# Rebalancing the HGRN2 gate, the Mamba row scaling and the HGRN2 score mask between ScalarE and VectorE

A Trainium2 kernel in raw Bass, reviewed for correctness before it was run.

## The reference

~~~python
import math
import jax, jax.numpy as jnp
from jax import lax
import numpy as np
D_MODEL = 2048
BATCH = 1
SEQ = 256
DEPTH = 2
D_MIX = D_MODEL
RET_HEADS = 4
RET_DIM = D_MIX // 4
RET_HEAD_DIM = RET_DIM // RET_HEADS
RET_CHUNK = 128
ROPE_BASE = 10000.0
HG_HEADS = 4
HG_DIM = D_MIX // 4
HG_HEAD_DIM = HG_DIM // HG_HEADS
HG_CHUNK = 64
M_DIM = D_MIX - RET_DIM - HG_DIM
M_HEAD_DIM = 64
M_HEADS = M_DIM // M_HEAD_DIM
M_GROUPS = 2
M_STATE = 128
M_CONV = 4
M_CHUNK = 128
M_CONV_DIM = M_DIM + 2 * M_GROUPS * M_STATE
D_FF = 4 * D_MODEL
DEEPNORM_ALPHA = (2 * DEPTH) ** 0.25
DEEPNORM_BETA = (8 * DEPTH) ** -0.25
LN_EPS = 1e-5
RMS_EPS = 1e-6
N_ADA = 6
IN_SPLITS = (RET_DIM, RET_DIM, RET_DIM, RET_DIM,
             HG_DIM, HG_DIM, HG_DIM, HG_DIM,
             M_DIM, M_CONV_DIM, M_HEADS)
IN_COLS = 4 * RET_DIM + 4 * HG_DIM + M_DIM + M_CONV_DIM + M_HEADS
kernel_name = "hymba_style_ret_hgrn2_ssd_deepnorm_adaln"
def layer_norm(x, g, b):
    xf = x.astype(jnp.float32)
    mu = jnp.mean(xf, axis=-1, keepdims=True)
    var = jnp.mean(jnp.square(xf - mu), axis=-1, keepdims=True)
    return ((xf - mu) * lax.rsqrt(var + LN_EPS) * g + b).astype(x.dtype)
def rms_norm(x):
    xf = x.astype(jnp.float32)
    return xf * lax.rsqrt(jnp.mean(jnp.square(xf), axis=-1, keepdims=True) + RMS_EPS)
def rotary(positions):
    inv_freq = 1.0 / (ROPE_BASE ** jnp.linspace(0.0, 1.0, RET_HEAD_DIM // 2, dtype=jnp.float32))
    ang = positions[..., None].astype(jnp.float32) * inv_freq
    return jnp.cos(ang)[:, :, None, :], jnp.sin(ang)[:, :, None, :]
def apply_rotary(t, cos, sin):
    half = t.shape[-1] // 2
    t1, t2 = t[..., :half], t[..., half:]
    return jnp.concatenate([t1 * cos - t2 * sin, t1 * sin + t2 * cos], axis=-1)
def chunked_scalar_decay(q, k, v, log_a, chunk):
    b, l, h, n = q.shape
    p = v.shape[-1]
    nc = l // chunk
    q = q.reshape(b, nc, chunk, h, n)
    k = k.reshape(b, nc, chunk, h, n)
    v = v.reshape(b, nc, chunk, h, p)
    cum = jnp.cumsum(log_a.astype(jnp.float32).reshape(b, nc, chunk, h), axis=2)
    mask = jnp.tril(jnp.ones((chunk, chunk), bool))[None, None, :, :, None]
    seg = cum[:, :, :, None, :] - cum[:, :, None, :, :]
    decay = jnp.exp(jnp.where(mask, seg, -jnp.inf))
    scores = jnp.einsum('bcihn,bcjhn->bcijh', q, k) * decay
    y_intra = jnp.einsum('bcijh,bcjhp->bcihp', scores, v)
    k_end = k * jnp.exp(cum[:, :, -1:, :] - cum)[..., None]
    states = jnp.einsum('bcjhn,bcjhp->bchnp', k_end, v)
    chunk_decay = jnp.exp(cum[:, :, -1, :])
    def step(s, inp):
        st, dc = inp
        return dc[..., None, None] * s + st, s
    s0 = jnp.zeros((b, h, n, p), jnp.float32)
    _, s_prev = lax.scan(step, s0, (jnp.moveaxis(states, 1, 0), jnp.moveaxis(chunk_decay, 1, 0)))
    s_prev = jnp.moveaxis(s_prev, 0, 1)
    y_inter = jnp.einsum('bcihn,bchnp->bcihp', q * jnp.exp(cum)[..., None], s_prev)
    return (y_intra + y_inter).reshape(b, l, h, p)
def chunked_vector_decay(q, k, v, log_f, chunk):
    b, l, h, dk = q.shape
    dv = v.shape[-1]
    nc = l // chunk
    def to_chunks(t):
        return jnp.moveaxis(t.reshape(b, nc, chunk, *t.shape[2:]), 1, 0)
    mask = jnp.tril(jnp.ones((chunk, chunk), bool))[None, :, :, None, None]
    def step(state, inp):
        qc, kc, vc, gc = inp
        cum = jnp.cumsum(gc, axis=1)
        rel = jnp.exp(jnp.where(mask, cum[:, :, None] - cum[:, None], -jnp.inf))
        scores = jnp.einsum('bihd,bjhd,bijhd->bijh', qc, kc, rel)
        y = (jnp.einsum('bijh,bjhv->bihv', scores, vc)
             + jnp.einsum('bihd,bhdv->bihv', qc * jnp.exp(cum), state))
        total = cum[:, -1]
        state = (jnp.exp(total)[..., None] * state
                 + jnp.einsum('bjhd,bjhv->bhdv', kc * jnp.exp(total[:, None] - cum), vc))
        return state, y
    s0 = jnp.zeros((b, h, dk, dv), jnp.float32)
    _, y = lax.scan(step, s0, (to_chunks(q), to_chunks(k), to_chunks(v),
                               to_chunks(log_f.astype(jnp.float32))))
    return jnp.moveaxis(y, 0, 1).reshape(b, l, h, dv)
def retention(q, k, v, g, positions):
    b, l, _ = q.shape
    q = q.reshape(b, l, RET_HEADS, RET_HEAD_DIM)
    k = k.reshape(b, l, RET_HEADS, RET_HEAD_DIM)
    v = v.reshape(b, l, RET_HEADS, RET_HEAD_DIM)
    cos, sin = rotary(positions)
    q = apply_rotary(q, cos, sin)
    k = apply_rotary(k, cos, sin) * (RET_HEAD_DIM ** -0.5)
    log_gamma = jnp.log(1.0 - jnp.exp2(-5.0 - jnp.arange(RET_HEADS, dtype=jnp.float32)))
    log_a = jnp.broadcast_to(log_gamma, (b, l, RET_HEADS))
    o = rms_norm(chunked_scalar_decay(q, k, v, log_a, RET_CHUNK))
    return jax.nn.silu(g.astype(jnp.float32)) * o.reshape(b, l, RET_DIM)
def hgrn2(q, f_raw, i, g, lb, norm_w):
    b, l, _ = q.shape
    f = lb + (1.0 - lb) * jax.nn.sigmoid(f_raw.astype(jnp.float32))
    log_f = jnp.log(f)
    k = 1.0 - f
    shp = (b, l, HG_HEADS, HG_HEAD_DIM)
    o = chunked_vector_decay(q.reshape(shp), k.reshape(shp), i.reshape(shp), log_f.reshape(shp), HG_CHUNK)
    o = rms_norm(o).reshape(b, l, HG_DIM) * norm_w
    return o * jax.nn.silu(g.astype(jnp.float32))
def causal_conv(u, w, bias):
    out = lax.conv_general_dilated(u, w.astype(u.dtype)[:, None, :], window_strides=(1,),
                                   padding=[(M_CONV - 1, 0)],
                                   dimension_numbers=('NWC', 'WIO', 'NWC'),
                                   feature_group_count=u.shape[-1])
    return out + bias
def mamba2(z, xbc, dt_raw, conv_w, conv_b, dt_bias, a_log, d_skip, norm_w):
    b, l, _ = z.shape
    xbc = jax.nn.silu(causal_conv(xbc, conv_w, conv_b))
    xs, bm, cm = jnp.split(xbc, [M_DIM, M_DIM + M_GROUPS * M_STATE], axis=-1)
    xs = xs.reshape(b, l, M_HEADS, M_HEAD_DIM)
    rep = M_HEADS // M_GROUPS
    bm = jnp.repeat(bm.reshape(b, l, M_GROUPS, M_STATE), rep, axis=2)
    cm = jnp.repeat(cm.reshape(b, l, M_GROUPS, M_STATE), rep, axis=2)
    dt = jax.nn.softplus(dt_raw.astype(jnp.float32) + dt_bias)
    a = -jnp.exp(a_log.astype(jnp.float32))
    y = chunked_scalar_decay(cm, bm, xs * dt[..., None], dt * a, M_CHUNK)
    y = y + xs * d_skip[:, None]
    y = y.reshape(b, l, M_DIM) * jax.nn.silu(z.astype(jnp.float32))
    y = rms_norm(y.reshape(b, l, M_GROUPS, M_DIM // M_GROUPS)).reshape(b, l, M_DIM)
    return y * norm_w
def hybrid_mixer(h, positions, lb, w_in, w_out, hg_norm_w, conv_w, conv_b, dt_bias, a_log, d_skip, m_norm_w):
    proj = h @ w_in
    idx = [int(s) for s in np.cumsum(IN_SPLITS)[:-1]]
    rq, rk, rv, rg, hq, hf, hi, hg, mz, mxbc, mdt = jnp.split(proj, idx, axis=-1)
    o_ret = retention(rq, rk, rv, rg, positions)
    o_hg = hgrn2(hq, hf, hi, hg, lb, hg_norm_w)
    o_m = mamba2(mz, mxbc, mdt, conv_w, conv_b, dt_bias, a_log, d_skip, m_norm_w)
    o = jnp.concatenate([o_ret, o_hg, o_m], axis=-1).astype(h.dtype)
    return o @ w_out
def setup_inputs(seed: int = 0) -> dict:
    key = jax.random.key(seed)
    ks = jax.random.split(key, 20)
    f32 = jnp.float32
    nrm = lambda k, shp, s: jax.random.normal(k, shp, f32) * s
    dt0 = jnp.exp(jax.random.uniform(ks[12], (DEPTH, M_HEADS), f32, math.log(1e-3), math.log(1e-1)))
    return {
        "x": nrm(ks[0], (BATCH, SEQ, D_MODEL), 1.0),
        "c": nrm(ks[1], (BATCH, D_MODEL), 1.0),
        "positions": jnp.tile(jnp.arange(SEQ, dtype=jnp.int32)[None], (BATCH, 1)),
        "lb_logits": nrm(ks[2], (DEPTH, HG_DIM), 0.1),
        "w_in": nrm(ks[3], (DEPTH, D_MODEL, IN_COLS), D_MODEL ** -0.5),
        "w_out": nrm(ks[4], (DEPTH, D_MIX, D_MODEL), D_MIX ** -0.5 * DEEPNORM_BETA),
        "w_ada": nrm(ks[5], (DEPTH, D_MODEL, N_ADA * D_MODEL), 0.3 * D_MODEL ** -0.5),
        "b_ada": nrm(ks[6], (DEPTH, N_ADA * D_MODEL), 0.02),
        "ln_g": 1.0 + nrm(ks[7], (DEPTH, 2, D_MODEL), 0.02),
        "ln_b": nrm(ks[8], (DEPTH, 2, D_MODEL), 0.02),
        "hg_norm_w": 1.0 + nrm(ks[9], (DEPTH, HG_DIM), 0.02),
        "m_conv_w": nrm(ks[10], (DEPTH, M_CONV, M_CONV_DIM), M_CONV ** -0.5),
        "m_conv_b": nrm(ks[11], (DEPTH, M_CONV_DIM), 0.02),
        "m_dt_bias": dt0 + jnp.log(-jnp.expm1(-dt0)),
        "m_a_log": jnp.log(jax.random.uniform(ks[13], (DEPTH, M_HEADS), f32, 1.0, 16.0)),
        "m_d": 1.0 + nrm(ks[14], (DEPTH, M_HEADS), 0.02),
        "m_norm_w": 1.0 + nrm(ks[15], (DEPTH, M_DIM), 0.02),
        "w1": nrm(ks[16], (DEPTH, D_MODEL, D_FF), D_MODEL ** -0.5),
        "w2": nrm(ks[17], (DEPTH, D_FF, D_MODEL), D_FF ** -0.5 * DEEPNORM_BETA),
    }
def reference(x, c, positions, lb_logits, w_in, w_out, w_ada, b_ada, ln_g, ln_b, hg_norm_w,
              m_conv_w, m_conv_b, m_dt_bias, m_a_log, m_d, m_norm_w, w1, w2):
    p = jax.nn.softmax(lb_logits.astype(jnp.float32), axis=0)
    lbs = jnp.cumsum(p, axis=0) - p[0]
    cond = jax.nn.silu(c)
    for l in range(DEPTH):
        ada = (cond @ w_ada[l] + b_ada[l])[:, None, :]
        sh_m, sc_m, g_m, sh_f, sc_f, g_f = jnp.split(ada, N_ADA, axis=-1)
        h = x * (1.0 + sc_m) + sh_m
        y = hybrid_mixer(h, positions, lbs[l], w_in[l], w_out[l], hg_norm_w[l], m_conv_w[l],
                         m_conv_b[l], m_dt_bias[l], m_a_log[l], m_d[l], m_norm_w[l])
        x = layer_norm(DEEPNORM_ALPHA * x + (1.0 + g_m) * y, ln_g[l, 0], ln_b[l, 0])
        h = x * (1.0 + sc_f) + sh_f
        y = jnp.square(jax.nn.relu(h @ w1[l])) @ w2[l]
        x = layer_norm(DEEPNORM_ALPHA * x + (1.0 + g_f) * y, ln_g[l, 1], ln_b[l, 1])
    return x
_drawn_inputs = setup_inputs
def setup_inputs(seed=0):
    import zlib
    import numpy as np
    out = dict(_drawn_inputs(seed))
    spreads = {}
    factors = {'lb_logits': 5.962, 'hg_norm_w': 8.0, 'm_conv_b': 5.687, 'm_d': 8.0, 'm_norm_w': 7.327}
    for name, (base, spread) in spreads.items():
        noise = np.random.default_rng([zlib.crc32(name.encode()), seed]).standard_normal(out[name].shape)
        drawn = base * np.exp(spread * noise) if base else spread * noise
        out[name] = __import__('jax').numpy.asarray(drawn.astype(out[name].dtype))
    for name, factor in factors.items():
        out[name] = (out[name] * factor).astype(out[name].dtype)
    return out
~~~

## The kernel before

This version passed the check below.

Parts that the change does not touch are left out, as marked.

~~~python
import math
from contextlib import ExitStack
import numpy as np
import concourse.bass as bass
from concourse import mybir
ALU = mybir.AluOpType
ACT = mybir.ActivationFunctionType
AX = mybir.AxisListType
F32 = mybir.dt.float32
F32R = mybir.dt.float32r
BF16 = mybir.dt.bfloat16
I32 = mybir.dt.int32
ds = bass.ds
P = 128
D = 2048
SEQ = 256
DEPTH = 2
KT = D // P
DFF = 4 * D
IN_COLS = 6672
UW = 1024
RAW_SLOTS, W_SLOTS, ADR_SLOTS = 9, 6, 3
PRO_SLOTS = 16
AHEAD = 4
ADA_LAG = 5
NPASS = 25
NUNIT = NPASS * KT
FF0 = 9
TAIL, LAST_TAIL = 4, 6
H_AT = {0: 0, 1: 1, 2: 2, 4: 3, 6: 4, 8: 5, 10: 6, 12: 7}
RES_AT = {4: (0, 0), 5: (0, 1), 7: (1, 0), 8: (1, 1), 10: (2, 0), 11: (2, 1), 14: (3, 0), 15: (3, 1)}
BY_POOL = [[], []]
GROUPS = 4
ALPHA = (2 * DEPTH) ** 0.25
LN_EPS, RMS_EPS = 1e-5, 1e-6
ADA_SEQ = [0, 1, 2, 3, 6, 7, 8, 9, 4, 5, 10, 11, 12, 13, 14, 15, 18, 19, 20, 21, 16, 17, 22, 23]
ADA_POS = {q: s for s, q in enumerate(ADA_SEQ)}
ADA_PLAN = [[(6, 0, 18), (7, 19, 34), (8, 35, 50), (9, 75, 92), (4, 93, 106), (5, 107, 134),
# ... lines 39 to 41 left out
ADA_AT = [{}, {}]
ADA_DUE = [{due: q for q, _, due in plan} for plan in ADA_PLAN]
# ... lines 44 to 48 left out
OUT_ORDER = [4, 5, 6, 7, 0, 1, 2, 3] + list(range(8, 16))
TWO_PI = 2 * math.pi
# ... lines 51 to 53 left out
MAGIC = 1.5 * 2.0 ** 23
K_ID, K_TRI, K_DG = 0, 128, 128 + 384
K_KEEP = K_DG + 1024
K_ML = K_KEEP
K_LM, K_FREQ = K_ML + 9 * 128, K_ML + 9 * 128 + 1024
K_ALL = K_FREQ + 64
T_C, T_HGW, T_CB, T_MNW, T_CW, T_LB, T_LNG, T_LNB = 192, 208, 216, 240, 256, 352, 360, 408
# ... lines 61 to 84 left out
def hybrid_trunk(nc, x, c, positions, lb_logits, w_in, w_out, w_ada, b_ada, ln_g, ln_b, hg_norm_w,
                 m_conv_w, m_conv_b, m_dt_bias, m_a_log, m_d, m_norm_w, w1, w2, consts, out):
    with ExitStack() as ctx:
        place = {"at": (nc.sbuf_base + 63) // 64 * 64}
        def sb(name, shape, dt=F32, at=None):
            size = int(np.prod(shape[1:])) * (2 if dt == BF16 else 4)
            if at is None:
# ... lines 92 to 96 left out
        X = sb("X", [P, 2, D])
        DIAG = sb("DIAG", [P, P], at=place["at"])
        HT = sb("HT", [P, KT, 2, SEQ], F32R)
# ... lines 100 to 105 left out
        RAW = sb("RAW", [P, RAW_SLOTS, UW])
        WL = sb("WL", [P, RAW_SLOTS, UW], F32R, at=raw_at)
        WH = sb("WH", [P, W_SLOTS, UW], F32R)
        ADR = sb("ADR", [P, ADR_SLOTS, UW])
        ACC = sb("ACC", [P, UW])
        K = sb("K", [P, K_KEEP])
        MLR = sb("MLR", [P, 9 * P], F32R)
        LM = sb("LM", [P, 8 * P], BF16)
        COS = sb("COS", [P, 2, 64])
        SIN = sb("SIN", [P, 2, 64])
        PT = sb("PT", [P, 456])
        ADA = sb("ADA", [P, DEPTH * 96])
        CT = sb("CT", [P, KT])
        LBT = sb("LBT", [P, DEPTH * 4])
        OML = sb("OML", [P, DEPTH * 4])
        MD = sb("MD", [P, DEPTH * 16])
        DTB = sb("DTB", [16, DEPTH])
        NA = sb("NA", [16, DEPTH])
        SC = sb("SC", [P, 2, KT])
        SH = sb("SH", [P, 2, KT])
        IDR = sb("IDR", [16, 16], F32R)
# ... lines 127 to 135 left out
        BN = sb("BN", [P, 2, 4, 6])
        MV = sb("MV", [P, 2, 2])
        NMR = sb("NMR", [P, 2])
        EPS = sb("EPS", [P, 1])
        RV = sb("RV", [P, 8])
        RR = sb("RR", [P, 8])
        RA = sb("RA", [P, 8])
        SSQ = sb("SSQ", [P, 8])
        DTC = sb("DTC", [P, 2, 2, 16])
        CROSSK = sb("CROSSK", [P, P])
        IDLE = sb("IDLE", [P, 4])
        TOTAL = sb("TOTAL", [P, 8])
        ACT_IDLE = sb("ACT_IDLE", [P, 1])
        SM = sb("SM", [P, P])
        SX = sb("SX", [P, P])
        w_at = place["at"]
        KB = 1024
        def W(name, kb, shape, dt=F32):
            return sb(name, shape, dt, at=w_at + kb * KB)
        XS = W("XS", 0, [P, 2, 1024])
        QT = W("QT", 8, [P, 4, SEQ])
        KTt = W("KTt", 12, [P, 4, SEQ])
        LF = W("LF", 16, [P, 2, 512])
        LFh = W("LFh", 16, [P, 2, 512], F32R)
        LFl = W("LFl", 4, [P, 2, 512], F32R)
        V = W("V", 20, [P, 2, 512])
        SG = W("SG", 24, [P, 2, 512])
        MS = W("MS", 28, [P, 8, P])
# ... lines 164 to 167 left out
        E, EQ = E2[:, 0], EQ2[:, 0]
        U = sb("U", [P, 8, SEQ], at=t2h_at + 8 * KB)
        CV = sb("CV", [P, 8, SEQ], at=t2l_at + 8 * KB)
        XD = sb("XD", [P, 2, 1024], at=t2h_at + 8 * KB)
        BU = W("BU", 4, [P, 4, SEQ])
        DTR = W("DTR", 1, [16, SEQ])
        BC = W("BC", 8, [P, 4, SEQ])
        CB2 = W("CB2", 12, [P, 4, SEQ])
        SB = W("SB", 12, [P, 2, 384])
        DTW = [sb(f"DTW{i}", [16, SEQ], at=w_at + (28 + i) * KB) for i in range(4)]
        CUM = sb("CUM", [16, SEQ], at=t2l_at + 14 * KB)
        CUMh = sb("CUMh", [16, SEQ], F32R, at=t2h_at)
        CUMl = sb("CUMl", [16, SEQ], F32R, at=t2h_at + 1 * KB)
        DTT = sb("DTT", [16, SEQ], at=t2l_at + 15 * KB)
        MW = sb("MW", [P, 2, 2, 384], at=t2l_at + 8 * KB)
        QK = W("QK", 20, [P, 2, 1024])
# ... lines 184 to 186 left out
        RSG = W("RSG", 12, [P, 2, 512])
        RQT = sb("RQT", [P, 4, SEQ], at=t2h_at + 8 * KB)
        RKT = sb("RKT", [P, 4, SEQ], at=t2h_at + 12 * KB)
        SR = sb("SR", [P, 4, 384], at=t2l_at + 8 * KB)
        RO = W("RO", 28, [P, 2, 512])
        ZS = W("ZS", 20, [P, 2, 1024])
        JUNK = W("JUNK", 24, [P, 8, P])
        TX = W("TX", 0, [P, 4, SEQ])
        TM = {1: W("TM1", 20, [P, 4, SEQ]), 2: W("TM2", 8, [P, 4, SEQ])}
        TM[3] = TM[2]
        HJ = W("HJ", 0, [P, P])
        LNG = W("LNG", 8, [P, D])
        GB = W("GB", 16, [P, D])
        LNB = W("LNB", 24, [P, D])
        Y4 = W("Y4", 0, [P, 4, 512])
        FS, SQ = Y4[:, 0:2, :], Y4[:, 2:4, :]
        PACC = [[ACC, W("ACC2", 24, [P, UW])], [W("ACC3", 28, [P, UW]), W("ACC4", 4, [P, UW])]]
        RAW2 = sb("RAW2", [P, PRO_SLOTS - RAW_SLOTS, UW], at=t2h_at)
        ST = W("ST", 0, [P, 4, P])
        CS = W("CS", 3, [KT, P])
        LMs = W("LMs", 8, [P, 1024])
        FREQ = W("FREQ", 12, [P, 64])
        POSI = sb("POSI", [P, 2], I32, at=w_at + 13 * KB)
        POSF = W("POSF", 14, [P, 2])
        ANG = W("ANG", 16, [P, 2, 64])
        RND = W("RND", 17, [P, 2, 64])
        S2 = W("S2", 18, [P, 2, 64])
        E16 = W("E16", 19, [P, KT])
        LX = W("LX", 20, [P, 8])
        LMX = W("LMX", 21, [P, 4])
        AL = W("AL", 22, [16, DEPTH])
        PS = ctx.enter_context(nc.psum_tensor("PS", [P, 8, 512], F32))
        PB = [PS[:, i, :] for i in range(8)]
        class Signal:
            def __init__(self, name, per=0, first=0):
                self.sem = ctx.enter_context(nc.semaphore(name))
# ... lines 223 to 353 left out
        HG_O = [(2, 8), (2, 11), (2, 14), (3, 4), (3, 8), (3, 11), (3, 14), (4, 4)]
        CONV = [(3, 4), (3, 5), (3, 7), (3, 8), (3, 10), (3, 11), (3, 13), (3, 14)]
        HG_EARLY = (1, 5)
        M_CUM, M_ARG = [3, 4, 5, 6, 7, 8, 10, 11], [4, 5, 6, 7, 8, 9, 11, 12]
        M_MUL, M_Y = [5, 6, 7, 8, 9, 10, 12, 13], [6, 7, 8, 9, 11, 12, 13, 14]
# ... lines 359 to 468 left out
        def _(pool):
            link = Order(pool, order["pool"])
            pool.memset(EPS[:, :], LN_EPS)
            pool.memset(RV[:, :], 1.0)
            pool.memset(RR[:, :], 1.0).then_inc(unit_done.sem, W_SLOTS)
            pool.memset(IDLE[:, :], 0.0)
            pool.memset(SSQ[:, :], 1.0).then_inc(ada_mac.sem, 2)
# ... lines 476 to 497 left out
            for layer in range(DEPTH):
                for p in range(FF0):
                    for kt in range(KT):
                        at, n = (p, kt), p * KT + kt
                        if p in (2, 3) and kt in HG_X1:
# ... lines 503 to 505 left out
                            if i == 0:
                                pool.wait_ge(hg_k.sem, hg_k.at(layer, 1))
                            kk = KTt[:, h, t * P:(t + 1) * P]
                            pool.tensor_tensor(E2[:, i % 2, 0:7, :], E2[:, i % 2, 0:7, :],
# ... lines 510 to 546 left out
        def _(act):
# ... lines 548 to 569 left out
            act.wait_ge(pro_cT.sem, 1)
            act.activation(E16[:, :], PB[0][:, 0:KT], ACT.Exp, scale=-1.0).then_inc(pro_act.sem, 1)
            for dst, src in loads:
                act.dma_start(dst, src, allow_slow_non_contiguous=True).then_inc(pro_in.sem, 16)
            act.wait_ge(pro_T.sem, 1)
            act.activation(PT[:, :], PB[1][:, 0:456], ACT.Copy).then_inc(pro_pt.sem, 1)
            act.wait_ge(pro_in.sem, 16 * 6)
            act.activation(AL[:, :], AL[:, :], ACT.Exp).then_inc(pro_act.sem, 1)
# ... lines 578 to 580 left out
            act.activation(SIN[:, :, :], ANG[:, :, :], ACT.Sin).then_inc(pro_act.sem, 1)
            act.activation(S2[:, :, :], ANG[:, :, :], ACT.Sin, scale=0.5).then_inc(pro_act.sem, 1)
            def hi_split(layer, n):
                w, k = unit_width(n), raw_slot(layer, n)
                act.wait_ge(raw_in[k].sem, raw_landed(layer, n))
                act.wait_ge(unit_done.sem, unit_done.at(layer, n + 1) - W_SLOTS)
                act.activation(WH[:, wh_slot(layer, n), 0:w], RAW[:, k, 0:w], ACT.Copy).then_inc(hi_done.sem, 1)
            def t_out(tt_, src, k, dst, hi_sig, scale, bias):
                for j in range(2):
                    s = scale[:, j:j + 1] if scale is not None else 1.0
                    b = bias[:, j:j + 1] if bias is not None else 0.0
                    cols = src[:, j * SEQ:(j + 1) * SEQ]
                    act.activation(tt_[:, (k + j) % 4, :], cols, ACT.Identity, bias=b, scale=s)
                    act.activation(dst[:, j, :], cols, ACT.Identity, bias=b, scale=s).then_inc(hi_sig.sem, 1)
            def h_tiles(layer, s, b):
                if b == 0:
# ... lines 597 to 599 left out
                for j in range(2):
# ... lines 601 to 604 left out
                    bias, scale = SH[:, s, kt:kt + 1], SC[:, s, kt:kt + 1]
                    act.activation(HTh[:, kt, :], cols, ACT.Identity, bias=bias, scale=scale).then_inc(hT_hi.sem, 1)
                    if kt >= 4:
                        act.wait_ge(hT_ready.sem, hT_ready.at(layer, 16 * s + kt - 3))
                    act.activation(TX[:, kt % 4, :], cols, ACT.Identity, bias=bias, scale=scale
                                   ).then_inc(hT_tx.sem, 1)
            def t2_chunk(layer, which, p, banks, kt0, count0, weights=None):
                act.wait_ge(t2_T.sem, t2_T.at(layer, which))
                for i, b in enumerate(banks):
# ... lines 614 to 621 left out
            def ln_sqrt(count, r0, r1):
                act.wait_ge(rs_in.sem, count)
                act.activation(RA[:, r0:r1], MV[:, r0:r1, 1], ACT.Sqrt, bias=EPS[:, 0:1]).then_inc(rs_act.sem, 1)
            def scale_ln(layer, s):
                act.wait_ge(ln_gb_in.sem, ln_gb_in.at(layer, 32 * (s + 1)))
                act.activation(LNG[:, :], LNG[:, :], ACT.Copy, scale=ALPHA)
                act.activation(LNB[:, :], LNB[:, :], ACT.Copy, scale=ALPHA).then_inc(ln_scaled.sem, 1)
            def next_split(layer, n):
                if n < NUNIT:
# ... lines 631 to 644 left out
            def evacuate(layer, p):
# ... lines 646 to 669 left out
                else:
                    for r, h in halves:
                        ins = act.activation(ZS[:, r, h * 512:(h + 1) * 512], bank(6, 2 * r + h)[:, :], ACT.Silu)
                ins.then_inc(set_free.sem, 1)
            def conv_tap3(layer, p, src, dst, first, count):
                act.wait_ge(set_free.sem, set_free.at(layer, p + 1))
                for j in range(count):
                    t = first + j
                    act.activation(dst[:, j, :], src[:, j, :], ACT.Identity, bias=cCB[:, t:t + 1],
                                   scale=cCW[:, 3, t:t + 1]).then_inc(cv_in.sem, 1)
            def hg_out(layer, i, p):
                h, t = divmod(i, 2)
# ... lines 682 to 692 left out
            for layer in range(DEPTH):
                for p in range(FF0):
                    for kt in range(KT):
                        n = p * KT + kt
                        if W_SLOTS <= n + AHEAD < FF0 * KT + 2:
                            hi_split(layer, n + AHEAD)
                        at = (p, kt)
                        if p == 0 and kt % 2 == 0 and kt < 14:
                            h_tiles(layer, 0, kt // 2 + 1)
                        if at == (1, 3) and layer == 0:
                            for r in range(2):
                                act.activation(X[:, r, :], X[:, r, :], ACT.Copy, scale=ALPHA)
                        if at == (8, 6):
                            scale_ln(layer, 0)
                        if at == (1, 1) and layer == 0:
                            act.wait_ge(pro_lm.sem, 1)
                        if kt == 1 and 1 <= p <= 7:
                            evacuate(layer, p - 1)
                        if at == (1, 4):
                            act.wait_ge(hg_f.sem, hg_f.at(layer, 4))
                            act.activation(E[:, :, :], EQ[:, :, :], ACT.Ln).then_inc(hg_lnf.sem, 1)
                        if at == (1, 9):
                            act.wait_ge(hg_logT.sem, hg_logT.at(layer, 1))
                            act.activation(LFh[:, 0, :], work(1, 0)[:, :], ACT.Copy)
                            act.activation(LFh[:, 1, :], work(1, 1)[:, :], ACT.Copy).then_inc(hg_log.sem, 1)
                        if p in (2, 3) and kt in HG_X1:
                            i = (p - 2) * 4 + HG_X1.index(kt)
                            act.wait_ge(hg_x.sem, hg_x.at(layer, i + 1))
                            if i >= 2:
                                act.wait_ge(hg_s.sem, hg_s.at(layer, i - 1))
                            if i >= 2 and i % 2 == 0:
                                act.wait_ge(hg_ek.sem, hg_ek.at(layer, i))
                            act.activation(E2[:, i % 2, 0:4, :], work(p, 0)[:, :], ACT.Exp)
                            act.activation(E2[:, i % 2, 4:8, :], work(p, 1)[:, :], ACT.Exp).then_inc(hg_e.sem, 1)
                        if (p, kt - 1) in HG_O:
                            hg_out(layer, HG_O.index((p, kt - 1)), p)
                        if p in (2, 3) and kt in HG_M and HG_M.index(kt) % 2:
                            i = (p - 2) * 4 + HG_M.index(kt)
                            act.wait_ge(hg_s.sem, hg_s.at(layer, i + 1))
                            if i > 1:
                                act.wait_ge(hg_o.sem, hg_o.at(layer, i - 1))
                            act.activation(SX[:, :], work(p, 0)[:, 0:P], ACT.Copy).then_inc(hg_sx.sem, 1)
                        if at == (3, 3):
                            conv_tap3(layer, 2, U, CV, 0, 8)
# ... lines 737 to 741 left out
                        if at == (4, 5):
                            act.wait_ge(dt_abs.sem, dt_abs.at(layer, 1))
                            act.activation(DTW[1][:, :], DTW[1][:, :], ACT.Exp, scale=-1.0).then_inc(dt_exp.sem, 1)
                        if at == (4, 6):
                            act.wait_ge(dt_u.sem, dt_u.at(layer, 1))
# ... lines 747 to 760 left out
                        if at == (4, 12):
                            act.wait_ge(dt_cum.sem, dt_cum.at(layer, 1))
                            act.activation(CUMh[:, :], CUM[:, :], ACT.Copy).then_inc(cum_hi.sem, 1)
                            act.wait_ge(dt_rows.sem, dt_rows.at(layer, 1))
                            act.activation(DTC[:, :, :, :], work(4, 2)[:, 0:64], ACT.Copy).then_inc(dt_ready.sem, 1)
                        if p == 5 and kt in M_ARG:
                            i = M_ARG.index(kt)
# ... lines 768 to 783 left out
                        if at == (6, 4):
# ... lines 785 to 787 left out
                            act.activation(RKT[:, 0:2, :], work(6, 2)[:, :], ACT.Copy)
                            act.activation(RKT[:, 2:4, :], work(6, 3)[:, :], ACT.Copy).then_inc(r_Te.sem, 1)
                        if at == (6, 9):
                            act.wait_ge(r_o.sem, r_o.at(layer, 1))
                            for t in range(2):
                                for h in range(4):
                                    ins = act.activation(JUNK[:, 4 * t + h, :], work(6, t)[:, h * P:(h + 1) * P], ACT.Square,
                                                         accum_out=SSQ[:, t * 4 + h:t * 4 + h + 1])
                            ins.then_inc(r_oe.sem, 1)
                            rsqrt(layer, 2, 8)
                        if at == (6, 14):
                            t2_chunk(layer, 2, 6, (2, 3), 0, 4)
                        if at == (7, 3):
                            act.wait_ge(m_z.sem, m_z.at(layer, 1))
                            for b in range(4):
                                ins = act.activation(ZS[:, b // 2, (b % 2) * 512:(b % 2 + 1) * 512], XS[:, b // 2, (b % 2) * 512:(b % 2 + 1) * 512],
                                                     ACT.Square, accum_out=SSQ[:, b:b + 1])
                            ins.then_inc(m_sq.sem, 1)
                            rsqrt(layer, 3, 4)
                        if at == (7, 7):
                            t2_chunk(layer, 3, 7, (0, 1, 2, 3), 8, 8, cMNW)
                layer_norm(layer, 0, FF0 * KT + AHEAD)
                for g in range(GROUPS):
                    def take_out(k, after, src):
                        if k % 2 == 0:
                            act.wait_ge(unit_done.sem, unit_done.at(layer, FF0 * KT + g * 64 + after))
                        if k == 0:
                            act.wait_ge(x_add.sem, x_add.at(layer, 8 + g * 8))
                        if k >= 2:
                            act.wait_ge(ff_sq.sem, ff_sq.at(layer, g * 8 + k - 1))
                        act.activation(FS[:, k % 2, :], src, ACT.Copy).then_inc(ff_out.sem, 1)
                    def square_high(k):
                        act.wait_ge(ff_sq.sem, ff_sq.at(layer, g * 8 + k + 1))
                        act.activation(T2h[:, 2 * k:2 * k + 2, :], SQ[:, k % 2, :], ACT.Copy).then_inc(ff_hi.sem, 1)
                    for m in range(4 * KT):
                        s, kt = divmod(m, KT)
# ... lines 824 to 842 left out
        def _(dve):
# ... lines 844 to 889 left out
            def tables():
# ... lines 891 to 902 left out
                for part in (C1, C2, C3):
                    link(stt(ANG[:, :, :], RND[:, :, :], -part, ANG[:, :, :], ALU.mult, ALU.add))
                ts(ANG[:, :, :], ANG[:, :, :], 3.1415925, -3.1415925, ALU.min, ALU.max).then_inc(pro_dve.sem, 1)
            def tables_end():
                dve.wait_ge(pro_act.sem, 5)
# ... lines 908 to 962 left out
            def rms(layer, k, cols, width_):
                ts(RV[:, 0:cols], SSQ[:, 0:cols], 1.0 / width_, RMS_EPS, ALU.mult, ALU.add).then_inc(rs_in.sem, 1)
                newton(rs_act.at(layer, k), RV[:, 0:cols], 0.0, RR[:, 0:cols], RA[:, 0:cols]).then_inc(rs_out.sem, 1)
            def row_stats(layer, adds):
                dve.wait_ge(x_add.sem, adds)
# ... lines 968 to 988 left out
            def norm(r, c0, c1):
                xc = X[:, r, c0:c1]
                ts(xc, xc, MV[:, r, 0:1], RR[:, r:r + 1], ALU.subtract, ALU.mult).then_inc(x_ready.sem, 1)
            def next_lo(layer, n):
                if n < NUNIT:
# ... lines 994 to 1012 left out
            def last_layer_norm(layer, p, k, passes, gate):
# ... lines 1014 to 1019 left out
                def rest(ch):
                    xc, cols = X[:, 0, ch * 512:(ch + 1) * 512], slice(ch * 512, (ch + 1) * 512)
                    stt(xc, xc, RR[:, 0:1], LNB[:, cols], ALU.mult, ALU.add).then_inc(ln_mul.sem, 1)
                def finish(ch):
                    xc, cols = X[:, 0, ch * 512:(ch + 1) * 512], slice(ch * 512, (ch + 1) * 512)
                    dve.wait_ge(ln_mul.sem, ch + 1)
                    stt(xc, LNG[:, cols], NMR[:, 0:1], xc, ALU.mult, ALU.add).then_inc(x_out.sem, 1)
                def finish_low(ch):
                    xc = X[:, 1, ch * 512:(ch + 1) * 512]
                    dve.wait_ge(ln_w.sem, ch + 1)
                    stt(xc, xc, RR[:, 1:2], work(p, ch)[:, :], ALU.mult, ALU.add).then_inc(x_out.sem, 1)
                dve.wait_ge(ada_cols.sem, cols_at(layer, gate))
                dve.wait_ge(x_add.sem, x_add.at(layer, k))
# ... lines 1033 to 1048 left out
                row_rstd(1)
                ts(DIAG[:, :], ident, NMR[:, 1:2], None, ALU.mult).then_inc(ln_diag.sem, 1)
                finish(0)
                finish(1)
# ... lines 1053 to 1083 left out
            def square_sum(layer, g, k):
                b0 = 4 * (k // 2 % 2) + k % 2 * 2
                dve.wait_ge(ff_out.sem, ff_out.at(layer, g * 8 + k + 1))
                y = FS[:, k % 2, :].rearrange("p (b n) -> p b n", b=2)
                tt(y, y, PS[:, b0:b0 + 2, 0:SEQ], ALU.add).then_inc(ff_sum.sem, 1)
                dve.wait_ge(ff_sum.sem, ff_sums(layer, g, k // 2) - 1 + k % 2)
                square(layer, g, k, FS[:, k % 2, :])
# ... lines 1091 to 1103 left out
                    link(tt(sh, sc, PT[:, T_LNB + 16 * li:T_LNB + 16 * li + 16], ALU.mult))
                    tt(sh, sh, shift, ALU.add)
                    tt(sc, sc, PT[:, T_LNG + 16 * li:T_LNG + 16 * li + 16], ALU.mult).then_inc(cols_set.sem, 1)
            def conv(layer, src, dst, j, t, last):
                dve.wait_ge(cv_in.sem, cv_in.at(layer, t + 1))
                for tap in (2, 1, 0):
                    sh = 3 - tap
                    ins = stt(dst[:, j, sh:SEQ], src[:, j, 0:SEQ - sh], cCW[:, tap, t:t + 1], dst[:, j, sh:SEQ],
                              ALU.mult, ALU.add)
                    if tap:
                        link(ins)
                if last:
                    ins.then_inc(cv_done.sem, 1)
            def hg_mask(layer, i, p):
                dve.wait_ge(hg_s.sem, hg_s.at(layer, i + 1))
                for b in range(2):
                    ins = tt(MS[:, 4 * b:4 * b + 4, :], work(p, 2 + b)[:, :].rearrange("p (l i) -> p l i", i=P),
                             LM[:, b * 512:(b + 1) * 512].rearrange("p (l i) -> p l i", i=P), ALU.mult)
                ins.then_inc(hg_ms.sem, 1)
                dve.wait_ge(hg_ms.sem, hg_ms.at(layer, i + 1))
                if i:
                    dve.wait_ge(hg_o.sem, hg_o.at(layer, i))
                link(tt(MS[:, 0:4, :], MS[:, 0:4, :], MS[:, 4:8, :], ALU.add))
                link(tt(MS[:, 0:2, :], MS[:, 0:2, :], MS[:, 2:4, :], ALU.add))
                tt(SM[:, :], MS[:, 0, :], MS[:, 1, :], ALU.add).then_inc(hg_sm.sem, 1)
            lo_split(0, 0)
            ada_out(4, 24, PB[3])
            sub_layer_cols(0, 0)
            for n in range(1, 4):
                lo_split(0, n)
            h_lo(0, 0, 0)
            for n in range(4, W_SLOTS):
                lo_split(0, n)
            for layer in range(DEPTH):
                for p in range(FF0):
                    for kt in range(KT):
                        n = p * KT + kt
                        at = (p, kt)
                        if p in (2, 3) and kt in HG_M:
                            hg_mask(layer, (p - 2) * 4 + HG_M.index(kt), p)
                        if (layer or n + AHEAD >= W_SLOTS) and n + AHEAD < FF0 * KT + 2:
                            lo_split(layer, n + AHEAD)
                        if p == 0 and kt % 2 == 0 and kt < 14:
                            h_lo(layer, 0, kt // 2 + 1)
                        if layer and p == 0 and kt in RES_AT:
                            residual(layer, 0, *RES_AT[kt])
                        if at == (8, 11):
                            sub_layer_cols(layer, 1)
                        if n - 2 in ADA_DUE[layer]:
                            q = ADA_DUE[layer][n - 2]
                            conditioning_out(q, p, ada_bank(n - 2))
                        if at == (0, 12) and layer == 0:
                            dve.wait_ge(pro_k.sem, 16 * 3)
                            dve.tensor_copy(LM[:, :], LMs[:, :]).then_inc(pro_lm.sem, 1)
                        if at == (1, 3):
                            dve.wait_ge(set_free.sem, set_free.at(layer, 1))
                            for h in range(4):
                                fh = EQ[:, 2 * h:2 * h + 2, :]
                                ts(fh, fh, cOML[:, h:h + 1], cLB[:, h:h + 1], ALU.mult, ALU.add
                                   ).then_inc(hg_f.sem, 1)
                            dve.wait_ge(hg_f.sem, hg_f.at(layer, 4))
                            ts(KTt[:, :, :], EQ[:, :, :], -1.0, 1.0, ALU.mult, ALU.add).then_inc(hg_k.sem, 1)
                        if at == (1, 11):
                            dve.wait_ge(hg_log.sem, hg_log.at(layer, 1))
                            for t in range(2):
                                ins = tt(LFl[:, t, :], work(1, t)[:, :], LFh[:, t, :].bitcast(F32), ALU.subtract)
                            ins.then_inc(hg_lo.sem, 1)
                        if p in (2, 3) and kt in HG_X1:
                            i = (p - 2) * 4 + HG_X1.index(kt)
                            h, t = divmod(i, 2)
                            dve.wait_ge(hg_e.sem, hg_e.at(layer, i + 1))
                            if i >= 2:
                                dve.wait_ge(hg_s.sem, hg_s.at(layer, i - 1))
                            tt(EQ2[:, i % 2], E2[:, i % 2], bc(QT[:, h, t * P:(t + 1) * P].unsqueeze(1), [P, 8, P]),
                               ALU.mult).then_inc(hg_eq.sem, 1)
                        for a in ADA_AT[layer].get(n, ()):
                            ada_mul(a)
# ... lines 1181 to 1185 left out
                        if at == (4, 4):
                            dve.wait_ge(set_free.sem, set_free.at(layer, 4))
                            link(ts(DTW[0][:, :], DTR[:, :], cDTB[:, 0:1], None, ALU.add))
                            stt(DTW[1][:, :], DTW[0][:, :], -1.0, DTW[0][:, :], ALU.mult, ALU.max
                                ).then_inc(dt_abs.sem, 1)
                        if at == (4, 5):
                            dve.wait_ge(dt_exp.sem, dt_exp.at(layer, 1))
                            ts(DTW[2][:, :], DTW[1][:, :], 1.0, None, ALU.add).then_inc(dt_u.sem, 1)
                        if at == (4, 6):
                            dve.wait_ge(hg_oe.sem, hg_oe.at(layer, 8))
                            rms(layer, 1, 8, P)
                            dve.wait_ge(rs_out.sem, rs_out.at(layer, 1))
                            for i in range(8):
                                lf = LF[:, i // 4, (i % 4) * P:(i % 4 + 1) * P]
# ... lines 1200 to 1235 left out
                        if at in ((5, 3), (5, 11)):
                            r = kt // 11
                            dve.wait_ge(set_free.sem, set_free.at(layer, 5))
                            qk = QK[:, r, :].rearrange("p (h f) -> p h f", f=64)
                            a1 = RA1[:, :].rearrange("p (h f) -> p h f", f=64)
# ... lines 1241 to 1275 left out
                        if at == (6, 9):
                            dve.wait_ge(r_oe.sem, r_oe.at(layer, 1))
                            rms(layer, 2, 8, P)
                            dve.wait_ge(rs_out.sem, rs_out.at(layer, 2))
                            for i in range(8):
                                cols = slice((i % 4) * P, (i % 4 + 1) * P)
                                ins = stt(RO[:, i // 4, cols], work(6, i // 4)[:, cols], RR[:, i:i + 1],
                                          RSG[:, i // 4, cols], ALU.mult, ALU.mult)
                            ins.then_inc(r_rows.sem, 1)
                        if at == (6, 14):
                            t2_chunk(layer, 2, 0, 4, 4)
                        if at == (7, 2):
                            dve.wait_ge(set_free.sem, set_free.at(layer, 7))
                            dve.wait_ge(m_ye.sem, m_ye.at(layer, 2))
                            for r in range(2):
                                ins = tt(XS[:, r, :], XS[:, r, :], ZS[:, r, :], ALU.mult)
                            ins.then_inc(m_z.sem, 1)
                        if at == (7, 3):
                            dve.wait_ge(m_sq.sem, m_sq.at(layer, 1))
                            rms(layer, 3, 4, 512)
                            dve.wait_ge(rs_out.sem, rs_out.at(layer, 3))
                            for b in range(4):
                                xs = XS[:, b // 2, (b % 2) * 512:(b % 2 + 1) * 512]
                                ins = ts(xs, xs, RR[:, b:b + 1], None, ALU.mult)
                            ins.then_inc(m_rows.sem, 1)
                        if at == (7, 7):
                            t2_chunk(layer, 3, 8, 8, 8)
                        if at == (8, 1):
                            gate_y(layer, 7, 0, 0, unit_done.at(layer, KT * (8)), 4)
                        if at == (8, 8):
                            row_stats(layer, x_add.at(layer, 4))
                layer_norm(layer, 0, 8, 4, unit_done.at(layer, KT * FF0), 5, FF0 * KT + AHEAD)
                for g in range(GROUPS):
                    for m in range(4 * KT):
                        s, kt = divmod(m, KT)
                        n = FF0 * KT + g * 64 + m
                        if n + AHEAD < (NUNIT + 2 if layer + 1 < DEPTH else NUNIT):
                            next_lo(layer, n + AHEAD)
                        if g == 0 and s == 0 and kt % 2 == 0 and kt < 14:
                            h_lo(layer, 1, kt // 2 + 1)
# ... lines 1316 to 1348 left out
        def _(pe):
# ... lines 1350 to 1503 left out
            def hg_output(layer, i, p):
                h, t = divmod(i, 2)
                cols = slice(h * P, (h + 1) * P)
                pe.wait_ge(hg_sm.sem, hg_sm.at(layer, i + 1))
                o = work(p, 2)[:, 0:P]
                ins = mm(o, SM[:, :], V[:, t, cols], start=True, stop=(t == 0))
# ... lines 1510 to 1519 left out
            for layer in range(DEPTH):
                for p in range(FF0):
# ... lines 1522 to 1524 left out
                    if p >= 2:
                        pe.wait_ge(set_free.sem, set_free.at(layer, p - 1))
                    if p == 3:
                        pe.wait_ge(hg_ms.sem, hg_ms.at(layer, 4))
                        pe.wait_ge(hg_sx.sem, hg_sx.at(layer, 2))
                    if p == 4:
                        pe.wait_ge(hg_ms.sem, hg_ms.at(layer, 8))
                        pe.wait_ge(hg_sx.sem, hg_sx.at(layer, 4))
                    if p == 5:
# ... lines 1534 to 1541 left out
                    for kt in range(KT):
# ... lines 1543 to 1554 left out
                        if p in (2, 3) and kt in HG_X:
# ... lines 1556 to 1558 left out
                            if i in (0, 4):
                                pe.wait_ge(set_free.sem, set_free.at(layer, p))
                            hg_levels(layer, i, p)
                        if p in (2, 3) and kt in HG_S:
                            hg_scores(layer, (p - 2) * 4 + HG_S.index(kt), p)
                        if at in HG_O:
                            if at == (4, 4):
                                pe.wait_ge(set_free.sem, set_free.at(layer, 4))
                            hg_output(layer, HG_O.index(at), p)
                        if at == (4, 8):
# ... lines 1569 to 1598 left out
                        if p == 5 and kt in M_CUM:
                            i = M_CUM.index(kt)
                            if i == 0:
                                pe.wait_ge(set_free.sem, set_free.at(layer, 5))
                                pe.wait_ge(cum_lo.sem, cum_lo.at(layer, 1))
                            if i >= 2:
# ... lines 1605 to 1628 left out
                        if at == (6, 3):
                            pe.wait_ge(set_free.sem, set_free.at(layer, 6))
                            pe.wait_ge(r_rot.sem, r_rot.at(layer, 2))
                            for w in range(2):
# ... lines 1633 to 1658 left out
                        if at == (7, 6):
                            pe.wait_ge(set_free.sem, set_free.at(layer, 7))
                            pe.wait_ge(m_rows.sem, m_rows.at(layer, 1))
                            rows_to_t2(XS, lambda b: work(7, b), 8)
                        if p >= 7:
# ... lines 1664 to 1673 left out
                        if n in ADA_DUE[layer]:
                            b_ = ada_bank(n)
                            if p == 1:
                                pe.wait_ge(set_free.sem, set_free.at(layer, 1))
                            if p in (2, 3):
                                pe.wait_ge(set_free.sem, set_free.at(layer, p))
                            if p == 5:
                                pe.wait_ge(m_arg.sem, m_arg.at(layer, 8))
# ... lines 1682 to 1740 left out
_INS = ["x", "c", "positions", "lb_logits", "w_in", "w_out", "w_ada", "b_ada", "ln_g", "ln_b", "hg_norm_w",
        "m_conv_w", "m_conv_b", "m_dt_bias", "m_a_log", "m_d", "m_norm_w", "w1", "w2"]
def kernel(**inputs):
# ... lines 1744 to 1748 left out
    for name in _INS + ["consts"]:
        a = constants() if name == "consts" else np.ascontiguousarray(inputs[name])
        arrays[f"in_{name}"] = a
        args.append(nc.dram_tensor(f"in_{name}", a.shape, mybir.dt.from_np(a.dtype), kind="ExternalInput").ap())
    args.append(nc.dram_tensor("out_0", (1, SEQ, D), F32, kind="ExternalOutput").ap())
# ... lines 1754 to 1757 left out
~~~

## The change

The change takes elementwise work off VectorE. The HGRN2 forget gate `f = lb + (1 - lb) * sigmoid`, its complement `k = 1 - f`, and the final RMS scaling of the Mamba rows move to ScalarE, using activations with per-partition scale and bias. In the HGRN2 score mask, two PSUM multiplies become one over both banks, and the three-step add tree over the eight levels becomes one `tensor_reduce` on a strided view. The existing semaphores keep their names and per-layer counts.

~~~diff
--- before.py
+++ after.py
@@ -707,11 +707,20 @@
                         if at == (1, 1) and layer == 0:
                             act.wait_ge(pro_lm.sem, 1)
                         if kt == 1 and 1 <= p <= 7:
                             evacuate(layer, p - 1)
-                        if at == (1, 4):
+                        if at == (1, 2):
+                            act.wait_ge(set_free.sem, set_free.at(layer, 1))
+                            for h in range(4):
+                                fh = EQ[:, 2 * h:2 * h + 2, :]
+                                act.activation(fh, fh, ACT.Identity, bias=cLB[:, h:h + 1], scale=cOML[:, h:h + 1]
+                                               ).then_inc(hg_f.sem, 1)
+                        if at == (1, 3):
                             act.wait_ge(hg_f.sem, hg_f.at(layer, 4))
                             act.activation(E[:, :, :], EQ[:, :, :], ACT.Ln).then_inc(hg_lnf.sem, 1)
+                        if at == (1, 10):
+                            act.activation(KTt[:, :, :], EQ[:, :, :], ACT.Identity, bias=1.0, scale=-1.0
+                                           ).then_inc(hg_k.sem, 1)
                         if at == (1, 9):
                             act.wait_ge(hg_logT.sem, hg_logT.at(layer, 1))
                             act.activation(LFh[:, 0, :], work(1, 0)[:, :], ACT.Copy)
                             act.activation(LFh[:, 1, :], work(1, 1)[:, :], ACT.Copy).then_inc(hg_log.sem, 1)
@@ -803,8 +812,14 @@
                                 ins = act.activation(ZS[:, b // 2, (b % 2) * 512:(b % 2 + 1) * 512], XS[:, b // 2, (b % 2) * 512:(b % 2 + 1) * 512],
                                                      ACT.Square, accum_out=SSQ[:, b:b + 1])
                             ins.then_inc(m_sq.sem, 1)
                             rsqrt(layer, 3, 4)
+                        if at == (7, 4):
+                            act.wait_ge(rs_out.sem, rs_out.at(layer, 3))
+                            for b in range(4):
+                                xs = XS[:, b // 2, (b % 2) * 512:(b % 2 + 1) * 512]
+                                ins = act.activation(xs, xs, ACT.Copy, scale=RR[:, b:b + 1])
+                            ins.then_inc(m_rows.sem, 1)
                         if at == (7, 7):
                             t2_chunk(layer, 3, 7, (0, 1, 2, 3), 8, 8, cMNW)
                 layer_norm(layer, 0, FF0 * KT + AHEAD)
                 for g in range(GROUPS):
@@ -1115,18 +1130,16 @@
                 if last:
                     ins.then_inc(cv_done.sem, 1)
             def hg_mask(layer, i, p):
                 dve.wait_ge(hg_s.sem, hg_s.at(layer, i + 1))
-                for b in range(2):
-                    ins = tt(MS[:, 4 * b:4 * b + 4, :], work(p, 2 + b)[:, :].rearrange("p (l i) -> p l i", i=P),
-                             LM[:, b * 512:(b + 1) * 512].rearrange("p (l i) -> p l i", i=P), ALU.mult)
-                ins.then_inc(hg_ms.sem, 1)
+                at = 4 * (1 - p % 2) + 2
+                tt(MS[:, :, :], PS[:, at:at + 2, :].rearrange("p b (l i) -> p (b l) i", i=P),
+                   LM[:, :].rearrange("p (l i) -> p l i", i=P), ALU.mult).then_inc(hg_ms.sem, 1)
                 dve.wait_ge(hg_ms.sem, hg_ms.at(layer, i + 1))
                 if i:
                     dve.wait_ge(hg_o.sem, hg_o.at(layer, i))
-                link(tt(MS[:, 0:4, :], MS[:, 0:4, :], MS[:, 4:8, :], ALU.add))
-                link(tt(MS[:, 0:2, :], MS[:, 0:2, :], MS[:, 2:4, :], ALU.add))
-                tt(SM[:, :], MS[:, 0, :], MS[:, 1, :], ALU.add).then_inc(hg_sm.sem, 1)
+                dve.tensor_reduce(SM[:, :], MS[:, :, :].rearrange("p l i -> p i l"), AX.X, ALU.add
+                                  ).then_inc(hg_sm.sem, 1)
             lo_split(0, 0)
             ada_out(4, 24, PB[3])
             sub_layer_cols(0, 0)
             for n in range(1, 4):
@@ -1154,16 +1167,8 @@
                             conditioning_out(q, p, ada_bank(n - 2))
                         if at == (0, 12) and layer == 0:
                             dve.wait_ge(pro_k.sem, 16 * 3)
                             dve.tensor_copy(LM[:, :], LMs[:, :]).then_inc(pro_lm.sem, 1)
-                        if at == (1, 3):
-                            dve.wait_ge(set_free.sem, set_free.at(layer, 1))
-                            for h in range(4):
-                                fh = EQ[:, 2 * h:2 * h + 2, :]
-                                ts(fh, fh, cOML[:, h:h + 1], cLB[:, h:h + 1], ALU.mult, ALU.add
-                                   ).then_inc(hg_f.sem, 1)
-                            dve.wait_ge(hg_f.sem, hg_f.at(layer, 4))
-                            ts(KTt[:, :, :], EQ[:, :, :], -1.0, 1.0, ALU.mult, ALU.add).then_inc(hg_k.sem, 1)
                         if at == (1, 11):
                             dve.wait_ge(hg_log.sem, hg_log.at(layer, 1))
                             for t in range(2):
                                 ins = tt(LFl[:, t, :], work(1, t)[:, :], LFh[:, t, :].bitcast(F32), ALU.subtract)
@@ -1292,13 +1297,8 @@
                             ins.then_inc(m_z.sem, 1)
                         if at == (7, 3):
                             dve.wait_ge(m_sq.sem, m_sq.at(layer, 1))
                             rms(layer, 3, 4, 512)
-                            dve.wait_ge(rs_out.sem, rs_out.at(layer, 3))
-                            for b in range(4):
-                                xs = XS[:, b // 2, (b % 2) * 512:(b % 2 + 1) * 512]
-                                ins = ts(xs, xs, RR[:, b:b + 1], None, ALU.mult)
-                            ins.then_inc(m_rows.sem, 1)
                         if at == (7, 7):
                             t2_chunk(layer, 3, 8, 8, 8)
                         if at == (8, 1):
                             gate_y(layer, 7, 0, 0, unit_done.at(layer, KT * (8)), 4)
~~~

## The check

The check is the build for the chip, then a run in the instruction-level simulator with its race detector on. The run must end, and the outputs must be finite and agree with the reference within bounds. The ways it can end:

A. it passes
B. a data race: two accesses to the same memory (SBUF, PSUM or DRAM) that nothing orders, a PSUM bank conflict among them
C. a semaphore race: a wait that different increments can meet, or an increment or clear that is not ordered with a wait and can change what the wait sees
D. deadlock or hang: instructions wait on each other for ever, whether the build finds the cycle, the simulator stops, or the run times out
E. NaN or inf turns up in an output or on the way
F. wrong values: finite, but they differ from the reference by more than the check allows
G. a read of memory that was never written or still holds another tile's data, or an access out of bounds
H. the build refuses the kernel: no space, an operand or instruction that the hardware rules do not allow, or a check of the builder such as low-precision accumulation
I. the chip stops the program with an error

## The review, before the run

**Gate on ScalarE (`EQ`, `hg_f`).** `evacuate(layer, 0)` on ACT fills `EQ` at (1,1). The in-place Identity at (1,2) waits `set_free.at(layer, 1)`, which evacuate's last instruction raises. There are four increments of `hg_f` per layer, as before. The Ln at (1,3) waits for four, so the same-engine read-after-write is fenced.

**`cLB`, `cOML` on a new engine.** Their definition and writer are not shown. ACT already uses `cCB` and `cCW`, so a shared scope is likely. At (1,2), `hi_split(22)` has waited for 17 finished units. Unit 16 needs VectorE's low split issued at iteration 12, so a VectorE write from the prologue or the previous layer's end is ordered. A write by ACT itself is covered by the `set_free` wait. Only a write placed late in pass 0 would escape.

**`KTt` and `hg_k`.** ACT now writes `KTt` at (1,10), over bytes that held `LNG` columns 1024 to 2047. In layer 1 `residual` runs on VectorE up to (0,15). At n=26, `hi_split(30)` waits for 25 units. Unit 24 needs `lo_split(24)`, issued by VectorE at (1,4), so everything VectorE knew at (1,3) has reached ACT.
- The visible reader, Pool, waits `hg_k.at(layer, 1)` at i == 0. There is one increment per layer.
- `EQ2[:, 0]` is overwritten by VectorE only after `hg_e`, raised by a later ACT instruction. The read at (1,10) is therefore finished.

**`E` one step earlier.** The Ln moves from (1,4) to (1,3). PE's earlier reads of any shared T2 bytes are covered by `unit_done`, and PE transposes only after `hg_lnf`.

**Mamba rows.** ACT squares `XS` at (7,3) and raises `m_sq`, then takes the square root in `rsqrt`. VectorE's `rms` raises `rs_out`, and ACT waits for it at (7,4) before scaling in place.
- There is no cycle. VectorE needs only `m_sq` and `rs_act`, both issued by ACT before (7,4), and the weight split for that step precedes the wait.
- `m_rows` keeps one increment, and PE waits for it at (7,6).
- `RR` gains an ACT reader.

**Mask.** `at = 4 * (1 - p % 2) + 2` is local to `hg_mask`, so the loop's `at` tuple is safe.
- It must name the banks of `work(p, 2)` and `work(p, 3)`. That helper is hidden, but work banks are those of pass p-1, so plain parity gives banks 6, 7 for p=2 and 2, 3 for p=3.
- The merge `(b l)` is uniform, since four steps of 128 make one bank of 512. `square_sum` already reads two banks in one VectorE instruction, and the Trainium skill's "Advanced Engine Details and Errata" allows this.
- `hg_ms` still follows the whole PSUM read. The wait on it precedes the reduce, and `hg_o` still protects `SM`.
- The view `p i l` with `AX.X` sums eight levels into [P, 128] in float32, the same sum in another order.
- The next write of `MS` follows the reduce: PE's `hg_output` waits for its `hg_sm`, and the next `hg_mask` waits for an `hg_s` that PE raises after that, as before.

**Builder and numerics.** Operand shapes that differ but hold the same count already occur in ACT calls, such as `DTC` from a flat PSUM slice. The Trainium skill's "ScalarE: Activation LUTs" gives `func(scale * in + bias)` with immediates or [128,1] pointers, which covers `bias=1.0` and `scale=RR[:, b:b + 1]`. Whether the builder accepts a literal bias of 1.0 on Identity, and Copy with a pointer scale, is not demonstrated in the visible code. Float32 rounding differences are negligible.

The place that deserves the least trust is the pair of hidden definitions: the bank mapping behind `work`, and the writer of `cLB` and `cOML`.

Chances: A 78, B 7, C 2, D 3, E 1, F 3, G 1, H 5, I 0.

Forecast: A

## The result

The version passed the check. It also gave the right result on a Trainium2 chip.

## Which parts matter

Each of these was run through the same check:

- the change without its part at lines 711 to 714 (from `if at == (1, 4):`) of the kernel before: deadlocked ("DeadlockException: Deadlock detected! / simulate(): machine quiescent with 42 timeline(s) still parked — deadlock: /   core 0 I-11478: parked on DeviceAcquire { device: Engine { engine: PE, component: WAIT_STAGE }, role: OTHER, parts: DeviceParts { mask: 65535, mode: 0 } }")
- the change without its part at lines 807 to 807 (from `if at == (7, 7):`) of the kernel before: deadlocked ("DeadlockException: Deadlock detected! / simulate(): machine quiescent with 46 timeline(s) still parked — deadlock: /   core 0 I-13367: parked on DeviceAcquire { device: Engine { engine: PE, component: WAIT_STAGE }, role: OTHER, parts: DeviceParts { mask: 65535, mode: 0 } }")
- the change without its part at lines 1158 to 1165 (from `if at == (1, 3):`) of the kernel before: failed with a data race ("RaceCondition: Single-core race (core 0) / WRITE(EQ2_109) without proper synchronization with prior op READ(EQ2_109) which is Activation instruction #92, but this WRITE is only synchronized with Activation instructions through #89. / Prior Instruction I-2931 : ACT Activation wait:S[hg_f]>=4 out=[dt.float32@E2_108_set:[[2048, 128], [1, 1024]]] in=[dt.float32@EQ2_109_set:[[2048, 128], [1, 1024]], 0, 1, 0] func=ActivationFunctionType.Ln  update:S[hg_lnf]++1")

## Why

**One producer per semaphore.** The change moves the increments of `hg_f`, `hg_k` and `m_rows` from VectorE to ScalarE. Each keeps its count per layer: four, one and one. The three runs test this from both sides.

- *ScalarE gate part left out.* ScalarE keeps `act.wait_ge(hg_f.sem, hg_f.at(layer, 4))` at (1,4), and no printed line raises `hg_f` any more. At (1,4), n = 20, so `hi_split(24)` stands before that wait and `hi_split(25)` after it. ScalarE parks there and splits no further weights; the `Ln` behind that wait never raises `hg_lnf`, and PE waits for `hg_lnf` before it transposes. The report shows a PE instruction parked, but does not name its semaphore.
- *ScalarE row scaling left out.* Nothing printed raises `m_rows`. PE waits for it at (7,6), before it transposes the rows. ScalarE's `t2_chunk` at (7,7) comes later in code order and waits on `t2_T`, so it would stand behind PE. The run deadlocked.
- *VectorE gate block kept.* Both engines then write `EQ`. The report names ScalarE's `Ln`, Activation #92, as reader, and a write ordered only through #89. In layer 0's (1,3), ScalarE issues `hi_split(23)`, two copies of `X`, then the `Ln`. `hi_split(23)` is therefore three Activations earlier, #89. VectorE issues `lo_split(23)` just before its (1,3) block. The counts fit if that function waits for the high part, but its body is left out. VectorE's write of `EQ` has then seen `hi_split(23)` and not the `Ln`.

**Reuse of `EQ`.** ScalarE now reads `EQ` at (1,3) for the `Ln` and at (1,10) for `KTt`. The next printed VectorE write into that buffer, `EQ2[:, i % 2]`, stands behind `dve.wait_ge(hg_e.sem, hg_e.at(layer, i + 1))`. ScalarE raises `hg_e` in pass 2, after both reads. Inside ScalarE, the wait for four `hg_f` increments separates the Identity writes from the `Ln`.

**`KTt`.** Pool, the printed reader, waits `hg_k.at(layer, 1)` at `i == 0`. The (1,10) branch stands above the (1,9) branch in the text. They belong to different values of `kt`, so (1,9) still runs first.

**Mamba rows.** ScalarE raises `m_sq`, VectorE's `rms` raises `rs_out`, and ScalarE waits for `rs_out.at(layer, 3)` before it reads `RR` as a scale. In the printed lines, that `rms` waits on nothing that ScalarE issues after (7,3), so no cycle shows. Dropping that `rs_out` wait would let ScalarE read `RR` early (not run).

**Mask.** The single multiply reads two whole PSUM banks. `hg_ms` is raised by it, and VectorE waits for `hg_ms` before the reduce, so PE's later overwrite and the reduce's read of `MS` are both ordered. `hg_o` still protects `SM`. The view `p l i -> p i l` with `AX.X` sums the eight levels that the old tree summed. Swapping the parity to `4 * (p % 2) + 2` would name the other pair of banks (not run).

**Not settled.** No run isolates the mask change, so only the pass and the chip result vouch for its banks and its sum. The definitions of `work`, `cLB` and `cOML` are left out. No run shows whether moving the `Ln` to (1,3) was needed, or that (1,10) is the only workable place for `KTt`.

## On a chip

The version was also run on a Trainium2 chip and gave the right result, so correctness on silicon rests on that stated outcome. Nothing shown gives the time on either side, so whether moving the work to ScalarE made the kernel faster stays open.

## The review in hindsight

The forecast of A was right. The deciding step was counting increments on the new engine: "There are four increments of `hg_f` per layer, as before", one `hg_k`, and "`m_rows` keeps one increment, and PE waits for it at (7,6)". The deadlocked runs show that the moved ScalarE parts are the needed producers.

The step on `EQ` also held. It observed that `EQ2[:, 0]` is overwritten by VectorE only after `hg_e`. The race in the run that kept VectorE's gate block shows what a VectorE write to that buffer meets when it comes earlier.

The review put 5 on H and doubted the literal bias of 1.0 on Identity and Copy with a pointer scale; the build accepted both. It named `work` and the writer of `cLB` and `cOML` as least trusted. These lie in left-out lines, and the pass answers them only as a whole.

## What to carry to other kernels

When work moves to another engine, count the increments of every semaphore it raises: removing the old producer without adding the new one deadlocked in both runs here. Keeping both can let the old one write a buffer that the new schedule already reads. A wait that asks for the first four increments gives no protection against a second writer. For each buffer written in place, find the next writer on the other engine and the wait that puts it after the last read.
